# A change to a kernel

A Trainium2 kernel in raw Bass. Each change is traced through the code before it is run; then its result is given, and at the end why.

## The inputs

From the reference program:

~~~python
D_MODEL = 1024
BATCH = 1
SEQ = 256
DEPTH = 2
PLE_DIM = 256
GRID_W = 64
NA_HEADS = 8
NA_HEAD_DIM = 64
NA_ROWS = 8
NA_COLS = 16
NA_BAND = 2 * NA_COLS
NA_NCB = GRID_W // NA_COLS
NA_WIDTH = NA_HEADS * NA_HEAD_DIM
MLA_HEADS = 8
MLA_NOPE = 64
MLA_ROPE = 32
MLA_V = 64
MLA_Q_LORA = 768
MLA_KV_LORA = 256
MLA_WIDTH = MLA_HEADS * MLA_V
ROPE_THETA = 10000.0
Q_BLOCK = 128
N_IN = 3 * NA_WIDTH + MLA_Q_LORA + MLA_KV_LORA + MLA_ROPE + 2 * D_MODEL
D_FF = 2816
N_EXPERTS = 8
TOP_K = 2
D_FF_EXPERT = 3584
N_DENSE = (DEPTH + 1) // 2
N_MOE = DEPTH // 2
DEEPNORM_ALPHA = (2 * DEPTH) ** 0.25
DEEPNORM_BETA = (8 * DEPTH) ** -0.25
LN_EPS = 1e-5
RMS_EPS = 1e-6
MASK_VALUE = -1e30
DEPTH_2 = 1
HEAD_DIM = 64
N_HEADS_A = 4
N_HEADS_C = 4
N_HEADS_D = 4
CONV_CH = 4 * HEAD_DIM
CONV_K = 3
MIX_WIDTH = (N_HEADS_A + N_HEADS_C + N_HEADS_D) * HEAD_DIM + CONV_CH
N_GROUPS = MIX_WIDTH // HEAD_DIM
BLOCK = 128
CMP_LEN = 32
CMP_STRIDE = 16
CMP_HIDDEN = 256
SEL_BLOCK = 64
N_SELECT = 16
def setup_inputs(seed=0):
    out = dict(first_inputs(seed))
    for name, value in second_inputs(seed + 1).items():
        if name != "x":
            out[name + "_2"] = value
    return out
def setup_inputs(seed=0):
    import zlib
    import numpy as np
    out = dict(_drawn_inputs(seed))
    spreads = {}
    factors = {'b_gate': 8.0,
     'q_norm_g': 8.0,
     'w_uq': 2.714,
     'kv_norm_g': 8.0,
     'na_rpb': 8.0,
     'moe_b_router': 3.648,
     'b_gate_2': 8.0,
     'g_q_nsa_2': 8.0,
     'g_k_cmp_2': 8.0,
     'g_k_slc_2': 8.0,
     'g_k_win_2': 8.0,
     'pe_k_cmp_2': 7.783,
     'g_q_dil_2': 8.0,
     'g_k_dil_2': 8.0,
     'g_out_2': 3.729,
     'g_ffn_2': 4.663}
    for name, (base, spread) in spreads.items():
        noise = np.random.default_rng([zlib.crc32(name.encode()), seed]).standard_normal(out[name].shape)
        drawn = base * np.exp(spread * noise) if base else spread * noise
        out[name] = jnp.asarray(drawn.astype(out[name].dtype))
    for name, factor in factors.items():
        out[name] = (out[name] * factor).astype(out[name].dtype)
    return out
~~~

## The kernel

This version passes the check below. Parts that the changes do not touch are left out, as marked.

~~~python
from contextlib import ExitStack
import numpy as np
import concourse.bass as bass
from concourse import mybir
from concourse.alu_op_type import AluOpType as ALU
F32 = mybir.dt.float32
F32R = mybir.dt.float32r
I32 = mybir.dt.int32
U32 = mybir.dt.uint32
ACT = mybir.ActivationFunctionType
AX_X = mybir.AxisListType.X
P = 128
SEQ = 256
QT = SEQ // P
D = 1024
DT = D // P
LAYERS = 2
HD = 64
ALPHA = (2 * LAYERS) ** 0.25
# ... lines 20 to 23 left out
MLA_H, NOPE, ROPE = 8, 64, 32
# ... lines 25 to 117 left out
    out, at = {}, 0
# ... lines 119 to 124 left out
PARAM_W = {"b_gate": 2 * 16, "q_norm_g": 2 * QLT, "kv_norm_g": 2 * KVLT, "ln1_g": 16, "ln1_b": 16, "ln2_g": 16,
           "ln2_b": 16, "router_b": 8, "router_w": DT * 8, "g_mix": DT, "b_gate_2": 12, "g_q_nsa": 1, "g_k_cmp": 1,
# ... lines 127 to 181 left out
def build(nc, t):
    with ExitStack() as ctx:
        base_of = {}
        def sb(name, shape, dt=F32):
            base_of[name] = -(-nc.sbuf_base // 32) * 32
            return ctx.enter_context(nc.sbuf_tensor(name, shape, dt))
        def parts(name, of, shape, first=0):
            return nc.alloc_sbuf_tensor_at(name, shape, F32R, offset=base_of[of] + 4 * first)
        def sem(name):
            return ctx.enter_context(nc.semaphore(name))
# ... lines 192 to 194 left out
        work = sb("work", [P, DT, SEQ])
# ... lines 196 to 220 left out
        def param(name):
            return params[:, slice(*PARAM_AT[name])]
        ring_lo = [parts(f"weights_rest{i}", "weight_ring", [P, SLOT], SLOT * i) for i in range(SLOTS)]
        q_na, k_na, v_na, v_mla = [tiles(a, n) for a, n in zip(cut(arena_gate, [1024] * 4), (4, 4, QT, QT))]
        ple_gates = [tiles(arena_mla[:, 2048 * l:2048 * (l + 1)], QT) for l in range(LAYERS)]
# ... lines 226 to 231 left out
        gates = [work, z]
# ... lines 233 to 236 left out
        lat, merged = work, work
# ... lines 238 to 243 left out
        assert base_of["arena_o"] == base_of["work"] + 5 * 4 * DT * SEQ
        ff_x_both = parts("ffn_in_both", "work", [P, 6, DT * SEQ])[:, 0:6:5, :]
# ... lines 246 to 260 left out
        shorts = [parts(f"expert_short{i}", of, [P, 2048], first) for i, (of, first) in enumerate(
            (("residual", 0), ("arena_gate", 2048), ("work", 0), ("arena_bias", 0), ("probs", 0), ("arena_mla", 2048)))]
# ... lines 263 to 293 left out
        stick_z, stick_work = [a[:, :, :].rearrange("p (h t) s -> p h (t s)", h=C_H)[:, :, 0:STICK] for a in (z, work)]
        after_first = slice(P, SEQ)
        sq_q, sq_kk, sq_qkd, sq_cmp = work[:, 0:2, :], work[:, 2, :], work[:, 4:8, :], tmp[:, 0, 0:N_CMP]
# ... lines 297 to 313 left out
        dve_ps = [ctx.enter_context(nc.psum_tensor(f"dve_ps{i}", [P, 512], F32)) for i in range(2)]
        job_ps = [ctx.enter_context(nc.psum_tensor(f"job_ps{i}", [P, 512], F32)) for i in range(4)]
        score_ps, turn_ps, out_ps = job_ps[0:2], job_ps[2], job_ps[3]
        layer_turn_ps = [(turn_ps, dve_ps[l % 2]) for l in range(LAYERS)]
        acc_ps = job_ps
        mix_ps = dve_ps + score_ps
# ... lines 320 to 345 left out
        rows_normed, rows_turned, row_spread, row_logs, row_roots = (
            [sem(f"rows_normed{i}") for i in range(QT)], sem("rows_turned"), sem("row_spread"), sem("row_logs"), sem("row_roots"))
        acc_ready, ple_unit_used, rows_scaled = sem("acc_ready"), sem("ple_unit_used"), sem("rows_scaled")
        merged_unit_used, alpha_ready, x_ready = sem("merged_unit_used"), sem("alpha_ready"), sem("x_ready")
        z_ready, latents_ready, rms_ready, x_squared = sem("z_ready"), sem("latents_ready"), sem("rms_ready"), sem("x_squared")
# ... lines 351 to 480 left out
        for at, (dmas, what) in enumerate(plan):
# ... lines 482 to 497 left out
        def in_units(l):
            units = []
            for i in range(IN_UNITS):
# ... lines 501 to 506 left out
                elif i == 4:
                    used = values_unit_used, l + 1
                elif i == 5:
# ... lines 510 to 539 left out
        def add_job(**job):
            jobs.append(dict(dict(keys=SEQ, bias=None, slope=0.0, times=None, vis=None, causal=False, gate=None, add=False, normed=None, rope=None), **job))
        for l in range(LAYERS):
            for h in range(NA_H):
                add_job(kind="na", q=q_na[rows(h), h // 2, :], k=k_na[rows(h), h // 2, :],
                        v=[v_na[:, i, h * HD:(h + 1) * HD] for i in range(QT)], out=o_na[:, h // 2, :],
                        at=rows(h), bias=na_bias[:, h])
            for h in range(MLA_H):
                turned = slice(rope_row(h), rope_row(h) + ROPE)
                add_job(kind="mla", q=q_nope[rows(h), h // 2, :], k=k_nope[rows(h), h // 2, :],
                        rope=(q_rope[turned, h // 4, :], k_rope[turned, :]),
# ... lines 551 to 556 left out
        for swapped in range(2):
            for h in range(A_H):
                window = (h + swapped) % 2
                add_job(kind="far", k=kk[rows(h), swapped, :], v=[(vw if window else vs)[:, i, :] for i in range(QT)],
                        causal=True, bias=const2["dist"], gate=gate_of[:, :, h, 1 + window], add=swapped == 1,
                        normed=(keys_swapped, 32) if swapped else (dve_tile_done, keys_normed), **into[h])
        for h in range(D_H):
            add_job(kind="far", q=qkd[rows(h), h // 2, :], k=qkd[rows(h), 2 + h // 2, :],
                    v=[vd[:, i, h * HD:(h + 1) * HD] for i in range(QT)], out=grp[:, 6 + h // 2, :], at=rows(h),
                    causal=True, bias=const2["dist_dil"], slope=SLOPES_D[h], times=const2["times_dil"], normed=(heads_normed, 1))
        for h in range(A_H):
            add_job(kind="far", k=k_cmp[rows(h), :], v=[v_cmp[0:N_CMP, :]], keys=N_CMP, bias=const2["dist_cmp"],
# ... lines 569 to 574 left out
        def _(sp):
# ... lines 576 to 584 left out
            def load_experts(turn):
                base = EXPERTS * turn
                for b in range(SLOTS):
                    if turn == 0:
                        sp.wait_ge(*(in_units(LAYERS - 1)[IN_UNITS - 1][2] if b < 2 else blocks[before_moe - SLOTS + b][1]))
# ... lines 590 to 628 left out
        def _(pool):
# ... lines 630 to 641 left out
            for l in range(LAYERS):
                pool.wait_ge(max_ready, layer_jobs * l + NA_H)
                if l < LAYERS - 1:
# ... lines 645 to 659 left out
                if l < LAYERS - 1:
# ... lines 661 to 688 left out
            pool.wait_ge(z_ready, 4 * LAYERS)
# ... lines 690 to 707 left out
            cw = param("conv_w")
# ... lines 709 to 718 left out
        def _(pe):
# ... lines 720 to 732 left out
            def dve_bank():
# ... lines 734 to 737 left out
                return dve_ps[i % 2]
# ... lines 739 to 757 left out
            def turn_rows(norm, banks):
                for i in range(QT):
                    for j in range(DT):
# ... lines 761 to 764 left out
                        if i == QT - 1 and j % 2:
                            m.then_inc(rows_turned, 1)
            def normed_x(k):
                return lambda i: (x_ready, DT * (k - 1) + i + 1)
# ... lines 769 to 819 left out
                            m = nc.tensor.matmul(out_ps[j["at"], p % 2 * SEQ + skip:(p % 2 + 1) * SEQ], j["v"][i], probsT[0:ks, b, i, 0:SEQ - skip],
                                                 start=i == 0, stop=two[0]["causal"] or i == tiles_k - 1, skip_group_check=skip > 0)
# ... lines 822 to 959 left out
            def experts(turn):
                base = EXPERTS * turn
                def tokens(it):
                    for k in range(DT):
                        m = nc.tensor.transpose(job_ps[k // 4][:, (k % 4) * CAP:(k % 4 + 1) * CAP],
# ... lines 965 to 983 left out
                def turn_h(it, g):
                    pe.wait_ge(moe_h_full, it * GROUPS_E + (g + 1))
                    for j in range(4):
                        m = nc.tensor.transpose(job_ps[2 + g % 2][:, j * CAP:(j + 1) * CAP], moe_h[0:CAP, j * P:(j + 1) * P],
                                                const("ident"))
                    m.then_inc(moe_h_turned, 1)
                def down(it, g, c):
# ... lines 991 to 998 left out
                    for k in range(2):
                        for i, (h, w) in enumerate(((h_hi, short), (h_hi, rest), (h_lo, short))):
                            for n_half in range(2):
                                m = nc.tensor.matmul(dve_ps[n_half][0:CAP, :], h[:, g % 2, 2 * c + k, :],
# ... lines 1003 to 1021 left out
                def last_beside(u):
                    if u == PUT_TURNED:
                        pe.wait_ge(put_picked, turn + 1)
                        for i in range(QT):
                            m = nc.tensor.transpose(job_ps[0][0:CAP, i * P:(i + 1) * P], pick_gate[:, i, :], const("ident"))
# ... lines 1027 to 1050 left out
                for columns in range(2):
                    done = 0
                    for c in range(2):
# ... lines 1054 to 1058 left out
                        for k in range(2):
                            for i, (h, w) in enumerate(((h_hi, short), (h_hi, rest), (h_lo, short))):
# ... lines 1061 to 1063 left out
                                m = nc.tensor.matmul(dve_ps[columns][0:CAP, :], h[:, g % 2, 2 * c + k, :],
# ... lines 1065 to 1093 left out
            for _ in range(START_BUSY):
                nc.tensor.matmul(act_ps[0][:, 0:SEQ], work[:, 0, 0:P], work[:, 0, :], start=True, stop=True)
            for l in range(LAYERS):
                xs = k_tiles(x)
                for i, (c0, c1) in enumerate(lat_blocks(l)):
                    if l == i == 0:
                        first_latents(weights(DT, c1 - c0, landed=False), xs)
                    elif l == 0 or i == 0:
# ... lines 1102 to 1179 left out
                assert layer_turn_ps[l][1] is dve_ps[(n.d + 1) % 2]
# ... lines 1181 to 1206 left out
                turn_rows(2 * l, dve_ps + job_ps[0:2])
                embedding(2, 4)
                if l == 0:
# ... lines 1210 to 1213 left out
                    keep_busy(dve_ps[n.d % 2], NORM_BUSY)
                    pe.wait_ge(act_tile_done, n.a)
                    turn_rows(2 * l + 1, act_ps + job_ps[0:2])
                else:
                    pe.wait_ge(x_ready, DT * (2 * l + 1))
                    def logits_by_expert():
                        product(dve_bank()[0:EXPERTS, 0:SEQ], [param("router_w")[:, 8 * k:8 * k + 8] for k in range(DT)], k_tiles(x))\
# ... lines 1221 to 1232 left out
                        nc.tensor.matmul(bank[:, 0:8], const("before"), sel[:, 0, 0:EXPERTS], start=True, stop=True)
# ... lines 1234 to 1236 left out
                    def first_tokens():
                        pe.wait_ge(first_picked, 1)
                        pe.wait_ge(x_tok_copied, 2 * QT)
                        for k in range(DT):
                            for i in range(QT):
                                m = nc.tensor.matmul(job_ps[k // 4][:, (k % 4) * CAP:(k % 4 + 1) * CAP],
# ... lines 1243 to 1253 left out
                    turn_rows(2 * l + 1, dve_ps + job_ps[0:2])
            norm_sum(const("ones"), k_tiles(work), lambda k: (x_squared, k + 1))
# ... lines 1256 to 1364 left out
            def mix(group, js):
# ... lines 1366 to 1369 left out
                for j in js:
                    for i in range(2):
# ... lines 1372 to 1374 left out
                        m = nc.tensor.matmul(mix_ps[j // 2][:, j % 2 * SEQ:(j % 2 + 1) * SEQ], mix_w[j // 4][:, k, j % 4 * P:(j % 4 + 1) * P],
                                             work[:, k, :], start=first and i == 0 and j % 2 == 0, stop=last and i == 1,
# ... lines 1377 to 1394 left out
            def side(p):
# ... lines 1396 to 1398 left out
                elif p == 1:
# ... lines 1400 to 1403 left out
                elif p == 2:
                    split_tiles(4)
                    split_rows(5)
                elif p == 3:
                    for u in (6, 7, 8):
                        split_tiles(u)
                elif p == 4:
                    stick_scores()
                elif p == 5:
# ... lines 1413 to 1417 left out
                elif p == 6:
# ... lines 1419 to 1426 left out
                elif p == 7:
# ... lines 1428 to 1431 left out
            attention(LAYERS * layer_pairs, hybrid_pairs, side)
# ... lines 1433 to 1441 left out
            swiglu(FFT2, lambda k: (ffn_x_split, DT * LAYERS + k + 1))
            assert (n.a, n.d, n.w, n.block) == (total.a, total.d, total.w, len(blocks)), (n.a, n.d, total.a, total.d)
        @block.scalar
        def _(act):
# ... lines 1446 to 1454 left out
            def square(out, src, done, width=None):
                nc.scalar.activation(out, src, ACT.Square).then_inc(done, 1)
            def logs_and_exps():
                nc.scalar.preload_act_table_set("natural_log_exp_and_others")
            def inverse_root_of_sum(two, scale, eps, done):
                read(two[:, 0, :], ACT.Ln, bias=const(eps), scale=scale)
                act.wait_ge(act_tile_done, n.a)
                nc.scalar.activation(two[:, 1, :], two[:, 0, :], ACT.Exp, scale=-0.5).then_inc(done, 1)
            def rows_root(norm):
                for i in range(QT):
                    act.wait_ge(row_spread, QT * norm + i + 1)
                    nc.scalar.activation(row_log[:, i:i + 1], row_mean[:, 2 * i + 1:2 * i + 2], ACT.Ln, bias=const("ln_eps"))\
                        .then_inc(row_logs, 1)
                    act.wait_ge(row_logs, QT * norm + i + 1)
                    nc.scalar.activation(row_root[:, i:i + 1], row_log[:, i:i + 1], ACT.Exp, scale=-0.5).then_inc(row_roots, 1)
            def normed_x(l, which, j, banks):
                if j % 2 == 0:
                    act.wait_ge(rows_turned, 4 * (2 * l + which - 1) + j // 2 + 1)
                at = slice(l * DT + j, l * DT + j + 1)
                nc.scalar.activation(x[:, j, :], banks[j // 2][:, j % 2 * SEQ:(j % 2 + 1) * SEQ], ACT.Identity,
                                     bias=param(f"ln{which}_b")[:, at], scale=param(f"ln{which}_g")[:, at]).then_inc(x_ready, 1)
            def inverse_root(out, **kw):
                read(out, ACT.Ln, bias=const("rms_eps")[kw.get("rows", slice(0, P)), :], **kw)
            def attention(first, pairs, fill, between=None, turns=None):
                def exp(a):
# ... lines 1480 to 1483 left out
                    for i in range(QT):
# ... lines 1485 to 1487 left out
                        m = nc.scalar.activation(probs[:, a % 2, i, 0:ks], src, ACT.Exp, bias=neg_max[:, a % 2, i:i + 1],
                                                 scale=j["slope"] or 1.0, accum_out=sums[:, a % 2, i:i + 1])
# ... lines 1490 to 1533 left out
            def tokens_short(q, half):
                act.wait_ge(x_rows_turned, q + 1)
                nc.scalar.activation(x_hi[:, 4 * half:4 * half + 4, :].rearrange("p k s -> p (k s)"),
                                     job_ps[half][:, 0:GROUP_W], ACT.Copy).then_inc(moe_x_short, 1)
            def experts(turn):
# ... lines 1539 to 1542 left out
                def h_short(it, g):
                    act.wait_ge(moe_h_turned, it * GROUPS_E + (g + 1))
                    nc.scalar.activation(h_hi[:, g % 2].rearrange("p f s -> p (f s)"), job_ps[2 + g % 2][:, 0:GROUP_W], ACT.Copy)\
                        .then_inc(moe_h_short, 1)
                def one(it, e, last, first=False):
                    nc.scalar.activation(silu_table[:, 0:1], const("one"), ACT.Silu)
                    for u in range(UNITS):
# ... lines 1550 to 1559 left out
                        if u == UNITS - 1 and last:
                            logs_and_exps()
                            act.wait_ge(last_columns, turn + 1)
                        elif u == UNITS - 1:
                            act.wait_ge(moe_unit_done, it * UNITS + UNITS)
                        if u == UNITS - 1 and last:
                            nc.scalar.activation(moe_y[0:CAP, 0:512], dve_ps[0][0:CAP, :], ACT.Copy).then_inc(last_y[0], 1)
                            act.wait_ge(moe_unit_done, it * UNITS + UNITS)
                            nc.scalar.activation(moe_y[0:CAP, 512:1024], dve_ps[1][0:CAP, :], ACT.Copy).then_inc(last_y[1], 1)
                        elif u == UNITS - 1:
                            for half in range(2):
                                m = nc.scalar.activation(moe_y[0:CAP, half * 512:(half + 1) * 512], dve_ps[half][0:CAP, :],
# ... lines 1572 to 1576 left out
                        elif not last:
# ... lines 1578 to 1609 left out
            for l in range(LAYERS):
                logs_and_exps()
# ... lines 1612 to 1614 left out
                square(z[:, :, :], lat[:, :, :], latents_ready)
                for j in range(4):
                    read(q_na[:, j, :], ACT.Copy, scale=HD ** -0.5)
# ... lines 1618 to 1632 left out
                for i in range(ROPE_TILES):
                    read(q_rope[:, i, :], ACT.Copy, scale=MLA_QK ** -0.5)
                in_short(8)
                for j in range(NOPE_TILES):
                    read(q_nope[:, j, :], ACT.Copy, scale=MLA_QK ** -0.5)
# ... lines 1638 to 1642 left out
                def gate_tiles(p):
                    for s in (2 * p, 2 * p + 1):
                        read(gates[s // DT][:, s % DT, :], ACT.Identity, bias=param("b_gate")[:, l * 16 + s:l * 16 + s + 1])
# ... lines 1646 to 1656 left out
                heads_block = ple_block_at[l] - 3
                act.wait_ge(*weights_landed(heads_block))
                for c in range(2):
                    act.wait_ge(*in_units(l)[IN_UNITS - 2 + c][2])
                    nc.scalar.activation(in_w[c][:, :], ring[:, heads_block % RING, c * 2048:(c + 1) * 2048], ACT.Copy)\
                        .then_inc(heads_w_short, 1)
                nc.scalar.activation(alpha_ident, const("ident"), ACT.Copy, scale=ALPHA).then_inc(alpha_ready, 1)
                units = layer_units(l)
                def short_w(i):
                    block, c, _ = units[i]
                    act.wait_ge(*weights_landed(block))
                    nc.scalar.activation(ff_w[i % 2][:, :], ring[:, block % RING, c * 2048:(c + 1) * 2048], ACT.Copy)\
                        .then_inc(act_w_short, 1)
                act.wait_ge(pv_ready, layer_pairs * (l + 1))
                for i in range(2):
                    short_w(i)
                d_ln = d_tiles + LAYER_D + 2 * DT
                def embedding(*js):
                    for j in js:
                        read(embedded[j % 2][:, j // 2 * 512:(j // 2 + 1) * 512], ACT.Copy, width=512)
                logs_and_exps()
                rows_root(2 * l)
                embedding(0, 1)
                for j in range(DT):
                    normed_x(l, 1, j, dve_ps + job_ps[0:2])
                    if j == 5:
                        embedding(2)
                embedding(3)
                def gate_rows(j):
                    read(ple_gates[l][:, j % 2, j // 2 * 512:(j // 2 + 1) * 512], ACT.Sigmoid, width=512)
                if l == 0:
                    for j in range(4):
                        gate_rows(j)
                    for i in range(QT):
                        for half in range(2):
                            read(z_rows[:, i, half * 512:(half + 1) * 512], ACT.Copy, width=512, scale=ALPHA)
                    act.wait_ge(rows_clear, 1)
                    at = Counts()
                    at.a, at.d, at.block = n.a, d_ln, ffn_first[0]
                    swiglu(ffn_units(FT, at), True)
                    d_tiles = d_ln + FT
                else:
                    for i in range(QT):
                        for half in range(2):
                            act.wait_ge(x_turned, 2 * i + half + 1)
                            nc.scalar.activation(x_tok[:, i, half * 512:(half + 1) * 512], acc_ps[2 * i + half][:, :], ACT.Copy)\
                                .then_inc(x_tok_copied, 1)
                    act.wait_ge(routed, 1)
                    nc.scalar.activation(route[:, 2:4], route[:, 0:2], ACT.Exp).then_inc(exp_gap, 1)
                    act.wait_ge(x_tok_copied, 2 * QT)
                    nc.scalar.activation(z_rows, x_tok, ACT.Copy, scale=ALPHA).then_inc(rows_scaled, 1)
                    for j in range(4):
                        gate_rows(j)
                        if j == 1:
                            act.wait_ge(ffn_x_split, DT * (l + 1))
                            expert_short(0, 0, free=False)
                            for half in range(2):
                                tokens_short(0, half)
                        if j == 2:
                            act.wait_ge(*layer_units(l)[6][2])
                            expert_short(0, 1, free=False)
                    expert_short(0, 2, free=False)
                    act.wait_ge(rows_sent, 16 * 2 * QT)
                    expert_short(0, 3, free=False)
                    act.wait_ge(z_summed, 4)
                    for u in (4, 5):
                        expert_short(0, u, free=False)
                    act.wait_ge(overflow_ready, 1)
                    more = act.value_load(overflow[0:1, 0:1], min_val=0, max_val=1)
                    experts(0)
                    with act.If(more > 0):
                        for turn in range(1, PASSES):
                            experts(turn)
                    d_tiles = d_ln + 3
                if l == 0:
                    latent_short(1, -3)
                    latent_short(1, -2)
                    logs_and_exps()
                rows_root(2 * l + 1)
                for j in range(DT):
                    if l == 0:
                        normed_x(l, 2, j, act_ps + job_ps[0:2])
                    else:
                        act.wait_ge(x_ready, DT * (2 * LAYERS - 1) + j + 1)
                        square(work[:, j, :], x[:, j, :], x_squared)
            def rooted(a, done):
                act.wait_ge(act_tile_done, n.a)
                nc.scalar.activation(a, a, ACT.Exp, scale=-0.5).then_inc(done, 1)
            def flat(a):
                return a.rearrange("p t s -> p (t s)")
            def mix_root():
                inverse_root_of_sum(std, 1.0 / D, "rms_eps", mix_root_ready)
            mix_root()
            def in2_short(u):
                block, c, _ = in2_units[u]
                act.wait_ge(*weights_landed(block))
                nc.scalar.activation(in_w[u % 2][:, :], ring[:, block % RING, c * 2048:(c + 1) * 2048], ACT.Copy)\
                    .then_inc(in2_act_short, 1)
            for u in range(2):
                in2_short(u)
            act.wait_ge(dve_tile_ready, d_tiles + 1)
            square(flat(sq_q), dve_ps[d_tiles % 2][:, :], head_squares_ready)
            act.wait_ge(dve_tile_ready, d_tiles + 2)
            square(sq_kk, dve_ps[(d_tiles + 1) % 2][:, 0:SEQ], head_squares_ready)
            inverse_root(flat(sq_q), width=512)
            rooted(sq_q, head_roots_ready)
            read(cmp_in[:, 0, :], ACT.Copy)
            inverse_root(sq_kk)
            rooted(sq_kk, head_roots_ready)
            read(flat(vsw), ACT.Copy, width=QT * VSW)
            act.wait_ge(gate_summed, 1)
            nc.scalar.activation(gate_s, gate_l, ACT.Exp, scale=-1.0).then_inc(gate_ready, 1)
            d_stick = d_tiles + 2
            def stick_logs(pair):
                act.wait_ge(dve_tile_done, d_stick + 2 * pair + 2)
                if pair == 0:
                    act.wait_ge(heads_normed, 1)
                at, to = [a[:, 2 * pair:2 * pair + 2, :] for a in (stick_z, stick_work)]
                nc.scalar.activation(to, at, ACT.Abs).then_inc(act_step, 1)
                act.wait_ge(act_step, 2 * pair + 1)
                nc.scalar.activation(to, to, ACT.Exp, scale=-1.0).then_inc(act_step, 1)
                act.wait_ge(act_step, 2 * pair + 2)
                nc.scalar.activation(to, to, ACT.Ln, bias=const("one")).then_inc(stick_log, 1)
            def stick_exp(pair):
                act.wait_ge(dve_tile_done, d_stick + 6 + 2 * pair)
                at = stick_z[:, 2 * pair:2 * pair + 2, :]
                nc.scalar.activation(at, at, ACT.Exp).then_inc(stick_attn, 1)
            def square_group(group):
                square(sq_grp[group], grp[:, 2 * group:2 * group + 2, :], group_squared)
            def mix_short(u):
                block, c = mix_units[u]
                act.wait_ge(*weights_landed(block))
                nc.scalar.activation(mix_w_parts[u], ring[:, block % RING, c * 2048:(c + 1) * 2048], ACT.Copy).then_inc(mix_w_short, 1)
            def root_group(group):
                inverse_root(flat(sq_grp[group]), width=512)
                rooted(sq_grp[group], group_roots_ready)
            def side(p):
                if p == 0:
                    read(flat(qkd[:, 0:2, :]), ACT.Copy, width=512)
                    in2_short(2)
                    read(flat(qkd[:, 2:4, :]), ACT.Copy, width=512)
                elif p == 1:
                    act.wait_ge(act_tile_done, n.a)
                    square(sq_qkd, qkd, head_squares_ready)
                    read(flat(vd), ACT.Copy, width=512)
                    in2_short(4)
                    inverse_root(flat(sq_qkd[:, 0:2, :]), width=512)
                    inverse_root(flat(sq_qkd[:, 2:4, :]), width=512)
                    rooted(sq_qkd, head_roots_ready)
                    read(flat(kc), ACT.Copy, width=512)
                elif p == 2:
                    read(flat(qc), ACT.Copy, width=512, scale=HD ** -0.5)
                    in2_short(6)
                    read(flat(vc), ACT.Copy, width=512)
                elif p == 3:
                    read(flat(cvc), ACT.Copy, width=512)
                    in2_short(8)
                    bank = ready()
                    nc.scalar.activation(gu[:, :, 2:2 + SEQ], tiles(bank[:, :], 2), ACT.Copy).then_inc(act_tile_done, 1)
                    read(flat(cvb), ACT.Copy, width=512)
                elif p == 4:
                    stick_logs(0)
                    stick_logs(1)
                    for at in hid_at:
                        read(hid_rows[at, :], ACT.Gelu_apprx_tanh, rows=at)
                    logs_and_exps()
                elif p == 5:
                    for i in range(2):
                        read(flat(hid[:, 2 * i:2 * i + 2, :]), ACT.Copy, width=2 * N_CMP)
                    stick_exp(0)
                    bank = ready()
                    nc.scalar.activation(k_cmp, bank[:, 0:N_CMP], ACT.Copy)
                    nc.scalar.activation(v_cmp[0:N_CMP, :], bank[0:N_CMP, HD:2 * HD], ACT.Copy).then_inc(act_tile_done, 1)
                    act.wait_ge(act_tile_done, n.a)
                    act.wait_ge(conv_done, 1)
                    square(sq_cmp, k_cmp, head_squares_ready)
                    inverse_root(sq_cmp, width=N_CMP)
                    rooted(sq_cmp, head_roots_ready)
                    square_group(GROUP_CONV)
                elif p == 6:
                    act.wait_ge(dve_tile_done, d_stick + 9)
                    square_group(GROUP_STICK)
                    mix_short(0)
                    mix_short(1)
                    root_group(GROUP_STICK)
                elif p == 7:
                    act.wait_ge(out_copied, LAYERS * layer_pairs + 6)
                    square_group(GROUP_D)
                    root_group(GROUP_D)
            def amid_copies(p, copied):
                if p == 6 and copied == 0:
                    stick_exp(1)
                elif p == 6:
                    root_group(GROUP_CONV)
            attention(LAYERS * layer_pairs, hybrid_pairs, side, amid_copies)
            act.wait_ge(out_copied, LAYERS * layer_pairs + hybrid_pairs)
            square_group(GROUP_A)
            mix_short(2)
            first_block = ffn_first[1]
            def ffn_short(u):
                act.wait_ge(*weights_landed(first_block))
                nc.scalar.activation(ff_w[u][:, :], ring[:, first_block % RING, u * 2048:(u + 1) * 2048], ACT.Copy).then_inc(ffn_w_short, 1)
            ffn_short(0)
            root_group(GROUP_A)
            act.wait_ge(group_normed, DT)
            ffn_short(1)
            for i, (j0, j1) in enumerate(LAST_STEPS):
                act.wait_ge(x_mixed, i + 1)
                square(z[:, j0:j1, :], x[:, j0:j1, :], x_mixed_squared)
            mix_root()
            for j in range(DT):
                act.wait_ge(rms_ready, DT + j + 1)
                nc.scalar.activation(ff_x[0][:, j, :], z[:, j, :], ACT.Copy).then_inc(ffn_x_short, 1)
            at = Counts()
            at.a, at.d, at.w, at.block = n.a, total.d - FFT2, total.w - FFT2 // 2, first_block
            swiglu(ffn_units(FFT2, at))
            assert n.a == total.a
        @block.vector
        def _(dve):
            n = Counts()
            V = nc.vector
            V.memset(work[:, 0, :], 0.0).then_inc(busy_cleared, 1)
            def ready():
                i = n.d
                n.d += 1
                dve.wait_ge(dve_tile_ready, i + 1)
                return dve_ps[i % 2]
            def step(ins):
                n.step += 1
                ins.then_inc(dve_step, 1)
                dve.wait_ge(dve_step, n.step)
            def copy(out, rows=slice(0, P), width=SEQ):
                V.tensor_copy(out, ready()[rows, 0:width]).then_inc(dve_tile_done, 1)
            def row_part(b):
                return z_rows[:, b // 2, b % 2 * 512:(b % 2 + 1) * 512]
            def row_spread_of(b, src):
                m = V.bn_stats(row_stats[:, 6 * b:6 * b + 6], src)
                if b % 2:
                    step(m)
                    V.bn_aggr(row_mean[:, b - 1:b + 1], row_stats[:, 6 * b - 6:6 * b + 6]).then_inc(row_spread, 1)
            def rows_normalised(norm, i, src):
                dve.wait_ge(row_roots, QT * norm + i + 1)
                for b in (2 * i, 2 * i + 1):
                    V.tensor_scalar(row_part(b), src(b), row_mean[:, 2 * i:2 * i + 1], row_root[:, i:i + 1], ALU.subtract, ALU.mult)\
                        .then_inc(rows_normed[i], 1)
            def second_norm(l, summed, order=range(4)):
                for i, b in enumerate(order):
                    dve.wait_ge(*summed(i))
                    V.tensor_tensor(row_part(b), row_part(b), acc_ps[b][:, :], ALU.add).then_inc(z_ready, 1)
                    dve.wait_ge(z_ready, 4 * l + i + 1)
                    row_spread_of(b, row_part(b))
                for i in range(QT):
                    rows_normalised(2 * l + 1, i, row_part)
            def first_norm(l):
                def bank(b):
                    return acc_ps[b][:, :]
                dve.wait_ge(merged_unit_used, 4 * l + 2)
                row_spread_of(0, bank(0))
                row_spread_of(2, bank(2))
                split_layer_w(l, 4)
                dve.wait_ge(acc_ready, 4 * l + 1)
                row_spread_of(1, bank(1))
                rows_normalised(2 * l, 0, bank)
                dve.wait_ge(merged_unit_used, 4 * l + 4)
                row_spread_of(3, bank(3))
                rows_normalised(2 * l, 1, bank)
                for j in range(DT + 1):
                    split_x(l, j)
            def split_x(l, j):
                if j < DT:
                    dve.wait_ge(x_ready, 2 * DT * l + j + 1)
                    V.tensor_copy(ff_x[0][:, j, :], x[:, j, :]).then_inc(ffn_x_short, 1)
                if j >= 1:
                    dve.wait_ge(ffn_x_short, DT * l + j)
# ... lines 1931 to 1945 left out
            def attention(first, pairs, between=None, fill=None, ahead=None, lag=1):
                def maxima(a):
# ... lines 1948 to 1954 left out
                    if a == LAYERS * layer_jobs:
                        dve.wait_ge(const2_loaded, 32)
                    if j["vis"] is not None:
                        step(V.tensor_tensor(probs[:, b, :, 0:ks], src[:, :, 0:ks], j["bias"], ALU.add))
                        src = probs[:, b, :, 0:ks]
                    if j["causal"]:
                        for i in range(QT):
                            m = V.tensor_tensor_reduce(probs[:, b, i, 0:SEEN[i]], src[:, i, 0:SEEN[i]], j["bias"][:, i, 0:SEEN[i]],
                                                       1.0, MASKED, ALU.add, ALU.max, rinv[:, b, i:i + 1])
                        step(m)
                    elif j["kind"] == "na":
                        if a % layer_jobs == 0:
                            dve.wait_ge(bias_masked, NA_H * (a // layer_jobs + 1))
                        for i in range(QT):
                            first = 2 * (QT - 1 - i)
                            m = V.tensor_tensor_reduce(probs[:, b, i, :], bank[:, i * SEQ:(i + 1) * SEQ],
                                                       j["bias"][:, first:first + SEQ // GRID_W, :], 1.0, MASKED,
# ... lines 1972 to 2082 left out
            def swiglu(units):
                w_first = [sem_value for kind, _, _, pair, (_, sem_value) in units if kind == "w2" and pair == 0][0]
                for u, (kind, _, _, pair, _) in enumerate(units):
# ... lines 2086 to 2092 left out
                    elif kind == "w3":
# ... lines 2094 to 2116 left out
            def router():
                V.tensor_copy(expert_logits, ready()[0:EXPERTS, 0:SEQ]).then_inc(dve_tile_done, 1)
                bank = ready()
                V.tensor_tensor(logits, tiles(bank[:, 0:16], QT),
                                param("router_b").unsqueeze(1).to_broadcast([P, QT, 8]), ALU.add).then_inc(dve_tile_done, 1)
# ... lines 2122 to 2158 left out
            def tokens_rest(q, half):
                dve.wait_ge(moe_x_short, 2 * q + (half + 1))
                at = slice(4 * half, 4 * half + 4)
                V.tensor_tensor(x_lo[:, at, :].rearrange("p k s -> p (k s)"), job_ps[half][:, 0:GROUP_W],
                                x_hi[:, at, :].rearrange("p k s -> p (k s)"), ALU.subtract).then_inc(moe_x_ready, 1)
            def experts(turn):
# ... lines 2165 to 2170 left out
                def h_rest(it, g):
                    dve.wait_ge(moe_h_short, it * GROUPS_E + (g + 1))
                    V.tensor_tensor(h_lo[:, g % 2].rearrange("p f s -> p (f s)"), job_ps[2 + g % 2][:, 0:GROUP_W],
                                    h_hi[:, g % 2].rearrange("p f s -> p (f s)"), ALU.subtract).then_inc(moe_h_done, 1)
                def last_rows(it, u):
# ... lines 2176 to 2180 left out
                    if u == PUT_COPIED:
                        dve.wait_ge(put_turned, turn + 1)
                        V.tensor_copy(put_gate[0:CAP, :], job_ps[0][0:CAP, 0:SEQ]).then_inc(put_ready, 1)
# ... lines 2184 to 2191 left out
                def one(it, last, rests=ALL_RESTS):
                    for u in range(UNITS):
# ... lines 2194 to 2203 left out
                        for ahead in range(rests[u], rests[u + 1]):
                            if ahead < UNITS:
                                expert_rest(it, ahead)
                            elif not last:
# ... lines 2208 to 2217 left out
            for l in range(LAYERS):
                if l:
                    for j in range(DT + 1):
                        if j < DT:
                            dve.wait_ge(x_ready, DT * (2 * l - 1) + j + 1)
# ... lines 2223 to 2229 left out
                for j in range(QLT + KVLT):
                    copy(lat[:, j, :])
                    if l:
                        if j in (0, 3):
                            latent_rest(l, -2 if j == 0 else -1)
                        elif j in (5, 7):
                            split_in_w(l, 0 if j == 5 else 1)
                    elif j == 1:
# ... lines 2238 to 2240 left out
                    elif j == 3:
                        dve.wait_ge(in_x_short, 1)
                        V.tensor_tensor(in_x[1][:, :, :], x[:, :, :], in_x[0][:, :, :], ALU.subtract).then_inc(in_x_split, 1)
                    elif j in (5, 6):
# ... lines 2245 to 2256 left out
                for j in range(QLT + KVLT):
                    if j < QLT:
                        g, r = param("q_norm_g")[:, l * QLT + j:l * QLT + j + 1], std[:, 1, :]
                    else:
                        g, r = param("kv_norm_g")[:, l * KVLT + j - QLT:l * KVLT + j - QLT + 1], tmp[:, 1, :]
# ... lines 2262 to 2359 left out
                else:
# ... lines 2361 to 2365 left out
                    for b in range(4):
# ... lines 2367 to 2373 left out
                        elif b > 1:
# ... lines 2375 to 2401 left out
            for j in range(DT):
                if j % 2 == 0:
                    dve.wait_ge(rows_turned, 4 * (2 * LAYERS - 1) + j // 2 + 1)
                at = slice((LAYERS - 1) * DT + j, (LAYERS - 1) * DT + j + 1)
                V.tensor_scalar(x[:, j, :], (dve_ps + job_ps[0:2])[j // 2][:, j % 2 * SEQ:(j % 2 + 1) * SEQ], param("ln2_g")[:, at],
                                param("ln2_b")[:, at], ALU.mult, ALU.add).then_inc(x_ready, 1)
            V.tensor_scalar(g_q8[:, 0:2], const("q_scale")[:, 0:2], param("g_q_nsa"), None, ALU.mult)
            step(V.tensor_scalar(g_q8[:, 2:4], const("q_scale")[:, 2:4], param("g_q_dil"), None, ALU.mult))
            dve.wait_ge(mix_root_ready, 1)
            act_tiles(1)
            rms_norm(z, x, param("g_mix"))
# ... lines 2413 to 2440 left out
            by_gain(kk[:, 0, :], bank[:, 0:SEQ], param("g_k_direct"), sq_kk).then_inc(dve_tile_done, 1)
            act_tiles(4)
            V.tensor_tensor(gate_l, gta, param("b_gate_2").unsqueeze(1).to_broadcast([P, QT, 12]), ALU.add)\
                .then_inc(gate_summed, 1)
            def windows():
                dve.wait_ge(cmp_swapped, 32)
                for of_v, win, pe_name in ((0, win_k, "pe_k"), (1, win_v, "pe_v")):
                    for half, r in enumerate((lower, upper)):
                        src = cmp_in[:, (half + of_v) % 2, :]
                        for part in range(2):
                            a = src[r, part * 16:part * 16 + 16 * N_CMP].rearrange("p (n s) -> p s n", s=16)[:, half::2, :]
                            e = param(pe_name)[r, part * 8:part * 8 + 8].unsqueeze(2).to_broadcast([HD, 8, N_CMP])
# ... lines 2453 to 2462 left out
            def norm_group(i, group):
                dve.wait_ge(group_roots_ready, i + 1)
                for k in range(2):
                    j = 2 * group + k
                    V.scalar_tensor_tensor(work[:, j, :], grp[:, j, :], param("g_out")[:, j:j + 1], sq_grp[group][:, k, :],
# ... lines 2468 to 2474 left out
            def split_group(i, group):
                short, rest = mix_x[group]
                normed = work[:, 2 * group:2 * group + 2, :]
# ... lines 2478 to 2481 left out
            def between(p):
# ... lines 2483 to 2486 left out
                elif p == 4:
# ... lines 2488 to 2490 left out
                elif p == 5:
                    stick_left(0)
                elif p == 6:
# ... lines 2494 to 2498 left out
            def side(p):
# ... lines 2500 to 2502 left out
                elif p == 1:
# ... lines 2504 to 2506 left out
                elif p == 2:
# ... lines 2508 to 2510 left out
                    by_gain(qkd[:, 2:4, :], qkd[:, 2:4, :], param("g_k_dil"), sq_qkd[:, 2:4, :]).then_inc(heads_normed, 1)
                    in2_rest(6)
                    in2_rest(7)
                elif p == 3:
                    in2_rest(8)
                elif p == 4:
                    stick_soft_of(0)
                    stick_soft_of(1)
                elif p == 5:
                    dve.wait_ge(head_roots_ready, 4)
                    by_gain(k_cmp, k_cmp, param("g_k_cmp"), sq_cmp).then_inc(heads_normed, 1)
                    stick_left(1)
                elif p == 6:
                    split_group(0, GROUP_CONV)
                    mix_rest(0)
                elif p == 7:
                    norm_group(2, GROUP_D)
            attention(LAYERS * layer_pairs, hybrid_pairs, between, side, ahead)
# ... lines 2529 to 2551 left out
            for j in range(DT + 2):
                if j < DT:
                    V.scalar_tensor_tensor(z[:, j, :], x[:, j, :], param("g_ffn")[:, j:j + 1], std[:, 1, :],
                                           ALU.mult, ALU.mult).then_inc(rms_ready, 1)
                if j >= 2:
                    dve.wait_ge(ffn_x_short, DT * LAYERS + j - 1)
# ... lines 2558 to 2560 left out
            for i, (r, c0, c1) in enumerate(OUT_STEPS):
                b = 2 * r + c0 // 512
                dve.wait_ge(*((acc_ready, 4 * LAYERS - 2 + b) if b < 3 else (down_used, total.w)))
                V.tensor_copy(out_rows[:, r, c0:c1], acc_ps[b][:, c0 % 512:c0 % 512 + c1 - c0]).then_inc(out_ready, 1)
            assert n.d == total.d and a_tiles[0] == total.a, (n.d, total.d, a_tiles, total.a)
def lay_out(inputs):
# ... lines 2567 to 2574 left out
    parts = {
        "b_gate": column(f["b_gate"]), "q_norm_g": column(f["q_norm_g"]), "kv_norm_g": column(f["kv_norm_g"]),
        "ln1_g": column(f["ln1_g"]), "ln1_b": column(f["ln1_b"]), "ln2_g": column(f["ln2_g"]), "ln2_b": column(f["ln2_b"]),
# ... lines 2578 to 2590 left out
    w_uq = f["w_uq"].reshape(LAYERS, Q_LORA, MLA_H, MLA_QK)
    by_row = sorted(range(MLA_H), key=lambda h: (h // 4, rope_row(h)))
    f["w_uq"] = np.concatenate([w_uq[:, :, by_row, NOPE:].reshape(LAYERS, Q_LORA, -1),
                                w_uq[:, :, :, :NOPE].reshape(LAYERS, Q_LORA, -1)], axis=2)
    w_ukv = f["w_ukv"].reshape(LAYERS, KV_LORA, MLA_H, 2 * NOPE)
    f["w_ukv"] = np.concatenate([w_ukv[:, :, :, :NOPE].reshape(LAYERS, KV_LORA, -1),
                                 w_ukv[:, :, :, NOPE:].reshape(LAYERS, KV_LORA, -1)], axis=2)
# ... lines 2598 to 2603 left out
    arrays["na_rpb"] = f["na_rpb"][:, :, row[:, :, None], col[:, None, :]].transpose(0, 2, 1, 3, 4).reshape(LAYERS, P, -1)
# ... lines 2605 to 2622 left out
~~~

## The check

Each version is built for the chip and then run in the instruction-level simulator with its race detector on. The run must end, and the outputs must be finite and agree with the reference within bounds. A version can fail by a data race, a semaphore race, a deadlock, NaN or inf, wrong values, a read of memory that it has not written, or a refusal by the build. The simulator fills memory that was never written with NaN and refuses most reads of bytes that still belong to an earlier tile. The race detector takes semaphore waits and drains, with what follows from them, as order. Queue order serves between TensorE's matmuls and transposes, except in the row-tile case below; on another engine it does not order a compute instruction's write after an earlier compute instruction's read, whatever the distance. It also counts as data races, when nothing orders them, two engines on one PSUM bank and 32-partition quadrant, reads included; two matmuls from different row tiles of one tiling mode into one bank and quadrant; and two Pool instructions in which different Q7 cores both read or both write the same 16 partitions, the cores being counted from each operand's start partition. A wait on an engine's compute instruction covers its earlier compute instructions. Most reads of SBUF or PSUM bytes last written under another tensor's name are refused, padding included.

## Change 1, to the kernel above

~~~diff
--- before.py
+++ after.py
@@ -1737,8 +1737,12 @@
                     if l == 0:
                         normed_x(l, 2, j, act_ps + job_ps[0:2])
                     else:
-                        act.wait_ge(x_ready, DT * (2 * LAYERS - 1) + j + 1)
-                        square(work[:, j, :], x[:, j, :], x_squared)
+                        if j % 2 == 0:
+                            act.wait_ge(rows_turned, 4 * (2 * LAYERS - 1) + j // 2 + 1)
+                        at = slice(l * DT + j, l * DT + j + 1)
+                        turned = (dve_ps + job_ps[0:2])[j // 2][:, j % 2 * SEQ:(j % 2 + 1) * SEQ]
+                        nc.scalar.activation(work[:, j, :], turned, ACT.Square, bias=param("ln2_b")[:, at],
+                                             scale=param("ln2_g")[:, at]).then_inc(x_squared, 1)
             def rooted(a, done):
                 act.wait_ge(act_tile_done, n.a)
                 nc.scalar.activation(a, a, ACT.Exp, scale=-0.5).then_inc(done, 1)
~~~

### Trace

1. One hunk, in the ScalarE block, branch `l == 1` of the second norm. The wait `x_ready >= DT * (2 * LAYERS - 1) + j + 1` and the square of SBUF `x[:, j, :]` are removed. The replacement waits on `rows_turned` for even j and runs one Square activation. It reads PSUM `(dve_ps + job_ps[0:2])[j // 2]`, columns `j % 2 * SEQ` onward, with bias `ln2_b` and scale `ln2_g`. It writes `work[:, j, :]` and increments `x_squared`.

2. Counts of `rows_turned`. TensorE runs `turn_rows(norm, banks)` with `if i == QT - 1 and j % 2: m.then_inc(rows_turned, 1)`. That fires at i = 1 and j = 1, 3, 5, 7, so four increments per norm. Norms 0, 1 and 2 bring the value to 12. The call `turn_rows(2 * l + 1, dve_ps + job_ps[0:2])` for l = 1 raises it to 13, 14, 15, 16. The new waits are 4·3 + j//2 + 1: 13 at j = 0, 14 at j = 2, 15 at j = 4, 16 at j = 6. Each value is reached and only TensorE increments it, so neither a hang nor a semaphore race arises here.

3. Banks and columns. j = 0 reads `dve_ps[0]` columns 0:256. j = 1 reads `dve_ps[0]` 256:512. j = 4 reads `job_ps[0]` 0:256, and j = 7 reads `job_ps[1]` 256:512. The list matches the one TensorE passes. The increment at j = 2b + 1, i = 1 comes from the last TensorE write into bank b. The Trainium skill, PSUM — Partial Sum Buffer, states that matmuls start and complete in program order. The write into each bank therefore precedes the ScalarE read.

4. Operands and values. `at` is `slice(8 + j, 9 + j)`, inside the width 16 of `ln2_g` and `ln2_b`, and has shape [128, 1]. ScalarE may read PSUM. The Trainium skill, ScalarE: Activation LUTs, gives the activation as func(scale·in + bias), with per-partition pointer operands allowed. The result is (g·t + b)², the square of what VectorE writes to `x` through `ALU.mult, ALU.add`. The arithmetic differs only in rounding, so values hold and the build has no ground to refuse.

5. Does another engine read these banks at the same time? The VectorE lines are:
`if j % 2 == 0: dve.wait_ge(rows_turned, 4 * (2 * LAYERS - 1) + j // 2 + 1)`
`V.tensor_scalar(x[:, j, :], (dve_ps + job_ps[0:2])[j // 2][:, j % 2 * SEQ:(j % 2 + 1) * SEQ], ...).then_inc(x_ready, 1)`.
These are the same banks, the same columns, all 128 partitions, and the same wait values 13 to 16.

6. Trip j = 0. Both engines are released by `rows_turned >= 13`. VectorE reads `dve_ps[0][:, 0:256]` and ScalarE reads `dve_ps[0][:, 0:256]`. Before the change ScalarE did not touch PSUM here. It waited for `x_ready >= 25`, which the VectorE read increments. That wait is gone. ScalarE's preceding instruction is `rows_root(3)`, which waits on `row_spread` and `row_logs`. Those come from before the turn, so they do not place ScalarE after VectorE's read.

7. Could VectorE be ordered after ScalarE instead? Inside its loop VectorE waits only on `rows_turned`. The printed waiter on `x_squared` is TensorE, in `norm_sum(const("ones"), k_tiles(work), lambda k: (x_squared, k + 1))`, which is issued after `turn_rows`. An increment of `rows_turned` to 13 cannot follow from it. VectorE's `mix_root_ready` wait comes after the loop. No wait links the two reads in either direction.

8. The other trips repeat this. j = 1 shares `dve_ps[0]` with no wait at all. j = 4 and 5 meet on `job_ps[0]` after value 15, and j = 6 and 7 meet on `job_ps[1]` after value 16. The check counts two engines on one bank and quadrant as a data race, reads included. The Trainium skill, PSUM — Partial Sum Buffer, reports a ScalarE read against a VectorE read on one bank and quadrant raising the collision error. All four quadrants are shared here.

9. Remaining effects of the dropped wait. The write to `work[:, j, :]` formerly followed VectorE's progress through `x_ready`. It now follows `rows_turned`, which follows `rows_normed` if the left-out lines of `turn_rows` wait on it, and those lines are left out. Later TensorE writes into these banks were formerly ordered after VectorE's reads through `x_ready` and then `x_squared`. That chain is also cut, which opens a second possible race. The lines that decide it are left out.

10. Weighing. Counts, shapes and values hold. The unordered ScalarE and VectorE reads of `dve_ps[0]` at j = 0 are met on every schedule, since no semaphore joins them, and they come before the possible later race on bank reuse. The forecast is a data race by PSUM bank conflict.

Verdict before the run: it fails with a data race (chance of passing: 3 in 100).

### Result

The version failed with a data race.

~~~text
PsumBankConflict: PSUM bank conflict (core 0): Activation READ(dve_ps0) and the earlier DVE READ(dve_ps0) both use PSUM bank 2, partitions 0-31, and nothing orders them: the earlier instruction is DVE instruction #1217 and engine Activation is only synchronized with DVE instructions through #1214.
Prior Instruction I-14640 : DVE TensorScalarPtr out=[dt.float32@residual_set+256:[[2048, 128], [1, 256]]] in=[dt.float32@dve_ps0_set+256:[[512, 128], [1, 256]], dt.float32@params_sb_set+89:[[263, 128], [1, 1]], dt.float32@params_sb_set+105:[[263, 128], [1, 1]]] op0=AluOpType.mult reverse0=False op1=AluOpType.add reverse1=False apply_transpose=False is_tensor_scalar_addr=False is_scalar_tensor_tensor=False is_tensor_tensor_scan=False negate_second_output=False  update:S[x_ready]++1
Current Instruction I-11976 : ACT Activation wait:S[rows_turned]>=13 out=[dt.float32@work_set:[[2048, 128], [1, 256]]] in=[dt.float32@dve_ps0_set:[[512, 128], [1, 256]], dt.float32@params_sb_set+104:[[263, 128], [1, 1]], dt.float32@params_sb_set+88:[[263, 128], [1, 1]], 0] func=ActivationFunctionType.Square  update:S[x_squared]++1
~~~

## Why change 1 failed

Another version passed the same check. Against the failing version:

~~~diff
--- before.py
+++ after.py
@@ -1737,12 +1737,8 @@
                     if l == 0:
                         normed_x(l, 2, j, act_ps + job_ps[0:2])
                     else:
-                        if j % 2 == 0:
-                            act.wait_ge(rows_turned, 4 * (2 * LAYERS - 1) + j // 2 + 1)
-                        at = slice(l * DT + j, l * DT + j + 1)
-                        turned = (dve_ps + job_ps[0:2])[j // 2][:, j % 2 * SEQ:(j % 2 + 1) * SEQ]
-                        nc.scalar.activation(work[:, j, :], turned, ACT.Square, bias=param("ln2_b")[:, at],
-                                             scale=param("ln2_g")[:, at]).then_inc(x_squared, 1)
+                        act.wait_ge(x_ready, DT * (2 * LAYERS - 1) + j + 1)
+                        square(work[:, j, :], x[:, j, :], x_squared)
             def rooted(a, done):
                 act.wait_ge(act_tile_done, n.a)
                 nc.scalar.activation(a, a, ACT.Exp, scale=-0.5).then_inc(done, 1)
@@ -1803,9 +1799,9 @@
                     act.wait_ge(act_tile_done, n.a)
                     square(sq_qkd, qkd, head_squares_ready)
                     read(flat(vd), ACT.Copy, width=512)
-                    in2_short(4)
                     inverse_root(flat(sq_qkd[:, 0:2, :]), width=512)
                     inverse_root(flat(sq_qkd[:, 2:4, :]), width=512)
+                    in2_short(4)
                     rooted(sq_qkd, head_roots_ready)
                     read(flat(kc), ACT.Copy, width=512)
                 elif p == 2:
@@ -1823,7 +1819,6 @@
                     stick_logs(1)
                     for at in hid_at:
                         read(hid_rows[at, :], ACT.Gelu_apprx_tanh, rows=at)
-                    logs_and_exps()
                 elif p == 5:
                     for i in range(2):
                         read(flat(hid[:, 2 * i:2 * i + 2, :]), ACT.Copy, width=2 * N_CMP)
@@ -1848,7 +1843,9 @@
                     square_group(GROUP_D)
                     root_group(GROUP_D)
             def amid_copies(p, copied):
-                if p == 6 and copied == 0:
+                if p == 5 and copied:
+                    logs_and_exps()
+                elif p == 6 and copied == 0:
                     stick_exp(1)
                 elif p == 6:
                     root_group(GROUP_CONV)
~~~

The change makes ScalarE read the turned banks directly, released by `rows_turned`, the same semaphore that releases VectorE's loop `V.tensor_scalar(x[:, j, :], (dve_ps + job_ps[0:2])[j // 2]...)`. At value 4·3 + 0 + 1 = 13, VectorE runs j = 0 and j = 1 on `dve_ps[0]`, and ScalarE runs j = 0 on the same bank. The message names this pair. I-14640 is VectorE's j = 1 read at `dve_ps0_set+256`. I-11976 is the new Square at j = 0, waiting only on `rows_turned >= 13`. The columns are disjoint, but the bank and quadrant are shared. The rule comes from the check: two engines on one bank and quadrant race, reads included. The Trainium skill, PSUM — Partial Sum Buffer, agrees: it measured a ScalarE read against a VectorE read raising the collision error, with disjoint columns too, and colliding readers mostly getting wrong data. A chip would be harmed wherever the reads overlap (not run).

In the passing kernel, VectorE's reads were safe because ScalarE never read those banks in this loop. The repair restores `act.wait_ge(x_ready, ...)` and `square(work[:, j, :], x[:, j, :], x_squared)`. ScalarE then reads SBUF `x` after VectorE has written it. That removes the second PSUM reader, so it is a cure. The diff's other hunks only move `in2_short(4)` and `logs_and_exps()` in the later attention stage and do not touch this loop.

The trace in hindsight. Step 5 found the second reader, and steps 6 and 7 decided the case. The message confirms the wait value 13 and the bank `dve_ps0`. It names VectorE's j = 1 read, columns 256:512, against ScalarE's j = 0 read, not step 6's same-column pair; step 8 covered j = 1 sharing that bank. Step 9 rested on left-out lines. Its second race, TensorE reusing the banks, is not settled, since the run stopped at the first conflict (not run). The passing version restores the `x_ready` then `x_squared` chain, so it does not have that gap.

To carry over. When a change moves an engine's read from an SBUF copy to the PSUM bank behind it, list every other engine that reads that bank under the same semaphore. Two engines released by the same semaphore value are unordered with each other unless some other wait joins them, and disjoint columns of one bank and quadrant do not separate them.
